# A change to a kernel

A Trainium2 kernel in raw Bass. Each change is traced through the code before it is run; then its result is given, and at the end why.

## The inputs

From the reference program:

~~~python
D_MODEL = 1024
BATCH = 1
SEQ = 256
DEPTH = 2
CHUNK = 64
Q_BLOCK = 128
EPS = 1e-6
N_EVEN = (DEPTH + 1) // 2
N_ODD = DEPTH // 2
A_HEADS = 8
A_NOPE = 64
A_ROPE = 32
A_V = 64
A_Q_LORA = 256
A_KV_LORA = 128
A_THETA = 10000.0
B_HEADS = 8
B_DH = 64
B_LEFT_CHUNKS = 8
B_BAND = B_LEFT_CHUNKS + 1
B_REL_CLIP = 128
EVEN_IN = A_Q_LORA + A_KV_LORA + A_ROPE + 3 * B_HEADS * B_DH
EVEN_MIX = A_HEADS * A_V + B_HEADS * B_DH
C_HEADS = 8
C_DH = 64
C_ROPE = C_DH // 4
ROPE_THETA = 500000.0
C_MIX = C_HEADS * 2 * C_DH
FF_DENSE = 2752
N_EXPERTS = 8
TOP_K = 2
FF_EXPERT = 3584
kernel_name = 'hybrid_mla_band_diffattn_moe_trunk'
_drawn_inputs = setup_inputs
def setup_inputs(seed: int = 0) -> dict:
    key = jax.random.key(seed)
    ks = iter(jax.random.split(key, 40))
    nrm = lambda shape, scale: jax.random.normal(next(ks), shape, jnp.float32) * scale
    gain = lambda shape: 1.0 + nrm(shape, 0.1)
    d = D_MODEL
    x = nrm((BATCH, SEQ, d), 1.0)
    positions = (jax.random.randint(next(ks), (BATCH, 1), 0, 8192, dtype=jnp.int32)
                 + jnp.arange(SEQ, dtype=jnp.int32)[None, :])
    return {
        'x': x,
        'positions': positions,
        'ev_norm_mix': gain((N_EVEN, d)),
        'ev_w_in': nrm((N_EVEN, d, EVEN_IN), d ** -0.5),
        'ev_g_cq': gain((N_EVEN, A_Q_LORA)),
        'ev_g_ckv': gain((N_EVEN, A_KV_LORA)),
        'ev_w_uq': nrm((N_EVEN, A_Q_LORA, A_HEADS, A_NOPE + A_ROPE), A_Q_LORA ** -0.5),
        'ev_w_ukv': nrm((N_EVEN, A_KV_LORA, A_HEADS, A_NOPE + A_V), A_KV_LORA ** -0.5),
        'ev_a_qnorm': gain((N_EVEN, A_NOPE + A_ROPE)),
        'ev_a_knorm': gain((N_EVEN, A_NOPE + A_ROPE)),
        'ev_b_qnorm': gain((N_EVEN, B_DH)),
        'ev_b_knorm': gain((N_EVEN, B_DH)),
        'ev_b_rel_bias': nrm((N_EVEN, B_HEADS, 2 * B_REL_CLIP + 1), 0.5),
        'ev_w_out': nrm((N_EVEN, EVEN_MIX, d), EVEN_MIX ** -0.5),
        'ev_norm_ff': gain((N_EVEN, d)),
        'ev_ff_gate': nrm((N_EVEN, d, FF_DENSE), d ** -0.5),
        'ev_ff_up': nrm((N_EVEN, d, FF_DENSE), d ** -0.5),
        'ev_ff_down': nrm((N_EVEN, FF_DENSE, d), FF_DENSE ** -0.5),
        'od_norm_mix': gain((N_ODD, d)),
        'od_w_qkv': nrm((N_ODD, d, 3 * C_MIX), d ** -0.5),
        'od_c_qnorm': gain((N_ODD, C_DH)),
        'od_c_knorm': gain((N_ODD, C_DH)),
        'od_lam_q1': nrm((N_ODD, C_DH), 0.1),
        'od_lam_k1': nrm((N_ODD, C_DH), 0.1),
        'od_lam_q2': nrm((N_ODD, C_DH), 0.1),
        'od_lam_k2': nrm((N_ODD, C_DH), 0.1),
        'od_c_subnorm': gain((N_ODD, 2 * C_DH)),
        'od_w_out': nrm((N_ODD, C_MIX, d), C_MIX ** -0.5),
        'od_norm_ff': gain((N_ODD, d)),
        'od_router': nrm((N_ODD, d, N_EXPERTS), d ** -0.5),
        'od_ex_gate': nrm((N_ODD, N_EXPERTS, d, FF_EXPERT), d ** -0.5),
        'od_ex_up': nrm((N_ODD, N_EXPERTS, d, FF_EXPERT), d ** -0.5),
        'od_ex_down': nrm((N_ODD, N_EXPERTS, FF_EXPERT, d), FF_EXPERT ** -0.5),
    }
def setup_inputs(seed=0):
    import zlib
    import numpy as np
    out = dict(_drawn_inputs(seed))
    spreads = {}
    factors = {'od_lam_k1': 8.0, 'od_lam_k2': 6.587}
    for name, (base, spread) in spreads.items():
        noise = np.random.default_rng([zlib.crc32(name.encode()), seed]).standard_normal(out[name].shape)
        drawn = base * np.exp(spread * noise) if base else spread * noise
        out[name] = __import__('jax').numpy.asarray(drawn.astype(out[name].dtype))
    for name, factor in factors.items():
        out[name] = (out[name] * factor).astype(out[name].dtype)
    return out
~~~

## The kernel

This version passes the check below. Parts that the changes do not touch are left out, as marked.

~~~python
import math
from contextlib import ExitStack
import numpy as np
import concourse.bass as bass
from concourse import mybir
F32 = mybir.dt.float32
F32R = mybir.dt.float32r
I32 = mybir.dt.int32
ALU = mybir.AluOpType
ACT = mybir.ActivationFunctionType
AX = mybir.AxisListType
P = 128
D = 1024
T = 256
TT = T // P
DC = D // P
# ... lines 17 to 19 left out
A_HEADS, A_NOPE, A_ROPE, A_V, A_QL, A_KVL = 8, 64, 32, 64, 256, 128
A_QK = A_NOPE + A_ROPE
B_HEADS, B_DH, B_CLIP = 8, 64, 128
EVEN_IN = A_QL + A_KVL + A_ROPE + 3 * B_HEADS * B_DH
O_CKV = A_QL
O_KR = O_CKV + A_KVL
O_BQ = O_KR + A_ROPE
O_BK = O_BQ + B_HEADS * B_DH
O_BV = O_BK + B_HEADS * B_DH
C_HEADS, C_DH, C_ROPE = 8, 64, 16
C_MIX = C_HEADS * 2 * C_DH
# ... lines 31 to 34 left out
N = 512
# ... lines 36 to 38 left out
FCH = -(-FF // N)
# ... lines 40 to 48 left out
G_AQ, G_AK, G_BQ, G_BK, G_CQ, G_CK, G_SUB = 35, 36, 37, 38, 39, 40, 41
G_ROWS = 42
# ... lines 51 to 83 left out
STREAM = weight_stream()
DENSE = len(STREAM)
EXPERT = expert_stream()
AT = {item: n for n, item in enumerate(STREAM)}
# ... lines 88 to 113 left out
def trunk(nc, w, out):
    with ExitStack() as ctx:
# ... lines 116 to 118 left out
        def sem(name):
            return ctx.enter_context(nc.semaphore(name))
# ... lines 121 to 124 left out
        xT_hi = sb("xT_hi", [P, DC, T], F32R)
        xT_lo = sb("xT_lo", [P, DC, T], F32R)
        hT_hi = sb("hT_hi", [P, 4, T], F32R)
        hT_lo = sb("hT_lo", [P, 4, T], F32R)
        xs = sb("xs", [P, TT, D])
        ident = sb("ident", [P, P])
# ... lines 131 to 138 left out
        gcol = sb("gcol", [P, G_ROWS])
# ... lines 140 to 156 left out
        psum_l = sb("psum_l", [P, 2 * C_HEADS, TT])
        rinv = sb("rinv", [P, 2 * C_HEADS, TT])
# ... lines 159 to 166 left out
        with ExitStack() as dense_stage:
            work = dense_stage.enter_context(nc.sbuf_tensor("work", [P, WORK], F32))
# ... lines 169 to 189 left out
        u0 = carve(work, 0, TT, EVEN_IN)
        qa = carve(work, 3904, TT, A_HEADS * A_QK)
        kva = carve(work, 5440, TT, A_HEADS * (A_NOPE + A_V))
        ka = carve(work, 7488, TT, A_HEADS * A_QK)
        bias = carve(work, 9024, B_HEADS, T)
        S0 = 7
        s0 = carve(work, 11072, S0, 384)
        qta, kta = carve(tail, 0, A_HEADS, T), carve(tail, 2048, A_HEADS, T)
        qtb, ktb = carve(tail, 4096, B_HEADS // 2, T), carve(tail, 5120, B_HEADS // 2, T)
        pt0 = carve(work, 7488, 2, 384)
# ... lines 200 to 213 left out
        u1 = carve(work, 0, TT, 3 * C_MIX)
# ... lines 215 to 219 left out
        pt1 = carve(work, C_MIX, 2, 384)
# ... lines 221 to 223 left out
        ps = ctx.enter_context(nc.psum_tensor("ps", [P, 8, N], F32))
# ... lines 225 to 240 left out
        unit_used = sem("unit_used")
# ... lines 242 to 289 left out
        max_ready = sem("max_ready")
        exp_done = sem("exp_done")
        diff_done = sem("diff_done")
        p_psum = sem("p_psum")
        p_turned = sem("p_turned")
        p_turned_mla = sem("p_turned_mla")
# ... lines 296 to 301 stand in the diff
        router_ready = sem("router_ready")
        h_ready = sem("h_ready")
        lam_sums = sem("lam_sums")
# ... lines 305 to 335 left out
        y_hi_ready = sem("y_hi_ready")
        y_lo_ready = sem("y_lo_ready")
        y_psum = sem("y_psum")
# ... lines 339 to 346 stand in the diff
            return slice(j % 2 * P, (j % 2 + 1) * P)
# ... lines 348 to 357 stand in the diff
        assert FF - (FCH - 1) * N <= 2 * P
        n_gains = 16
        n_rows = 9
        IN_J = -(-EVEN_IN // N)
        QKV_J = 3 * C_MIX // N
        def cols(j, total):
            return j * N, min(N, total - j * N)
        def blocks(bank, n=4):
            return ps[:, bank, 0:n * P].rearrange("p (a b) -> p a b", b=P)
        def quarter(f):
            half, t = divmod(f, 2)
            return t, half
        def gains(first, n, width):
            return gcol[:, first:first + n].unsqueeze(2).to_broadcast([P, n, width])
# ... lines 372 to 375 left out
        def _(sp):
            for t in range(TT):
                sp.dma_start(h[:, t, :], w["x"][0, t * P:(t + 1) * P, :]).then_inc(x_landed[t], 16)
            def other_gains():
                sp.wait_ge(gain_ones, 1)
                for first, name in ((G_FF0, "ev_norm_ff"), (G_MIX1, "od_norm_mix"), (G_FF1, "od_norm_ff")):
                    sp.dma_start(gain_rows[first:first + DC, :], w[name][0].rearrange("(k p) -> k p", p=P)).then_inc(gains_landed, 16)
                sp.dma_start(gain_rows[G_C:G_C + 2, :], w["ev_g_cq"][0].rearrange("(k p) -> k p", p=P)).then_inc(gains_landed, 16)
                sp.dma_start(gain_rows[G_C + 2:G_C + 3, :], w["ev_g_ckv"]).then_inc(gains_landed, 16)
                sp.dma_start(gain_rows[G_SUB:G_SUB + 1, :], w["od_c_subnorm"]).then_inc(gains_landed, 16)
# ... lines 386 to 476 left out
        def _(act):
            chain = [0]
            def link(ins):
                chain[0] += 1
                ins.then_inc(act_chain, 1)
                act.wait_ge(act_chain, chain[0])
# ... lines 483 to 494 left out
            def split_to(end):
                for n in range(done[0], min(end, DENSE)):
                    if n == 0:
                        act.wait_ge(first_landed, 16)
                        act.activation(w_hi[:, 0, 0:UNIT // 2], raw[:, 0, 0:UNIT // 2], ACT.Copy).then_inc(first_hi, 1)
                        act.wait_ge(landed[0], 16)
                        act.activation(w_hi[:, 0, UNIT // 2:UNIT], raw[:, 0, UNIT // 2:UNIT], ACT.Copy).then_inc(hi_ready, 1)
                        continue
                    act.wait_ge(landed[raw_of(n)], 16 * landings(n))
                    if n >= SPLIT:
                        act.wait_ge(unit_used, n - SPLIT + 1)
                    for r, a, m in pieces(n):
                        ins = act.activation(w_hi[0:r, n % SPLIT, a:a + m], raw[0:r, raw_of(n), a:a + m], ACT.Copy)
                    ins.then_inc(hi_ready, 1)
                done[0] = max(done[0], end)
# ... lines 510 to 525 left out
            def norm_roots(k):
                act.wait_ge(act_chain, chain[0])
                act.activation(root[:, 2 * k:2 * k + TT], ssq[:, 2 * k:2 * k + TT], ACT.Sqrt,
                               scale=1.0 / D, bias=eps[:, 0:1]).then_inc(root_ready, 1)
            def project(kind, layer, u, total, chunks):
                for j in chunks:
# ... lines 532 to 534 left out
                    if j == 0:
                        act.wait_ge(rstd_ready, 2 * layer + 1)
                    act.wait_ge(unit_used, n + 1)
                    act.activation(u[:, 0, a:a + m], ps[:, 4 + 2 * (j % 2), 0:m], ACT.Copy,
                                   scale=rstd[:, 4 * layer:4 * layer + 1]).then_inc(proj_act[layer], 1)
            def turn_q(f, dst, rows, col):
                act.wait_ge(qk_psum, f + 1)
                act.activation(dst, blocks(f % 4)[0:rows], ACT.Copy, scale=gcol[0:rows, col:col + 1]).then_inc(q_turned, 1)
            def exponentials(u, unit, s, slot):
                act.wait_ge(max_ready, unit + 1)
                act.activation(s[:, slot, 0:P], s[:, slot, 0:P], ACT.Exp, scale=-1.0,
                               bias=negmax[:, u, 0:1], accum_out=psum_l[:, u, 0:1])
                act.activation(s[:, slot, P:384], s[:, slot, P:384], ACT.Exp, scale=-1.0,
                               bias=negmax[:, u, 1:2], accum_out=psum_l[:, u, 1:2]).then_inc(exp_done, 1)
            def turn_p(head, pt):
                act.wait_ge(p_psum, head + 1)
# ... lines 551 to 563 stand in the diff
            norm_part(0, 1)
            split_to(1)
            norm_part(0, 2)
# ... lines 567 to 600 left out
            act.activation(rs[:, 32:48], ss[:, 32:48], ACT.Sqrt, scale=1.0 / A_ROPE, bias=eps[:, 0:1]).then_inc(a_roots, 1)
# ... lines 602 to 604 left out
            act.activation(sq_b, u0[:, :, O_BQ:O_BV], ACT.Square).then_inc(u_squared, 1)
            act.wait_ge(u_sums, 2)
            act.activation(rs[:, 48:80], ss[:, 48:80], ACT.Sqrt, scale=1.0 / B_DH, bias=eps[:, 0:1]).then_inc(u_roots, 1)
# ... lines 608 to 610 left out
                    turn_q(4 * t + 2 * half, qta[0:A_QK, 4 * half:4 * half + 4, t * P:(t + 1) * P], A_QK, G_AQ)
            for t in range(TT):
                turn_q(8 + 2 * t, qtb[:, :, t * P:(t + 1) * P], P, G_BQ)
# ... lines 614 to 628 stand in the diff
            norm_square(1, 0)
            norm_part(6, 1)
            norm_square(1, 1)
# ... lines 632 to 635 left out
            for j in range(FCH + 1):
                for t in range(TT):
                    if j < FCH:
                        split_to(AT["gate", j, t] + SPLIT + 1)
                    if j >= 1:
                        m = cols(j - 1, FF)[1]
                        whole, s = m // P, TT * (j - 1) + t
                        bank = LAST_BANK if j == FCH and t == 1 else 3
# ... lines 644 to 668 left out
            for m in range(2):
# ... lines 670 to 675 left out
                act.activation(part_groups(rs, m), part_groups(ss, m), ACT.Sqrt, scale=1.0 / C_DH, bias=eps[:, 0:1]).then_inc(u_roots, 1)
            project("qkv", 1, u1, 3 * C_MIX, range(4, QKV_J))
            for t in range(TT):
# ... lines 679 to 685 stand in the diff
                act.activation(half_heads(rs, half), half_heads(ss, half), ACT.Sqrt, scale=1.0 / (2 * C_DH), bias=eps[:, 0:1]).then_inc(o_roots, 1)
            for i in range(C_HEADS + TURN_LAG):
                if i < C_HEADS:
                    for m in range(2):
                        exponentials(2 * i + m, A_HEADS + B_HEADS + 2 * i + m, s1, (2 * i + m) % S1)
                if i == C_HEADS:
                    load_root_table()
                if i == C_HEADS + 1:
                    square_outputs(0)
# ... lines 695 to 704 stand in the diff
                act.wait_ge(landed[r], i * (16 * len(EXPERT) // RAW) + 16 * (DENSE_LANDINGS[r] + q // RAW + 1))
                act.wait_ge(unit_used, i * len(EXPERT) + DENSE + q - SPLIT + 1)
                act.activation(w_hi[:, (DENSE + q) % SPLIT, :], raw[:, r, :], ACT.Copy).then_inc(hi_ready, 1)
            def gathered_hi(p, half):
                act.wait_ge(gather_psum, 4 * p + 2 * half + 1)
                bank = GATHER_BANK[2 * half]
                act.activation(xT_hi[:, 4 * half:4 * half + 4, :], ps[:, bank:bank + 2, :].rearrange("p b (c n) -> p (b c) n", n=T),
                               ACT.Copy).then_inc(x_hi_ready, 1)
            def gathered_lo(p, half):
                act.wait_ge(gather_psum, 4 * p + 2 * half + 2)
                bank = GATHER_BANK[2 * half + 1]
                act.activation(xT_lo[:, 4 * half:4 * half + 4, :], ps[:, bank:bank + 2, :].rearrange("p b (c n) -> p (b c) n", n=T),
                               ACT.Copy).then_inc(x_lo_ready, 1)
# ... lines 718 to 729 left out
            def expert(i, even, p, begun, gathers):
                first = i * len(EXPERT) + DENSE
# ... lines 732 to 812 left out
        def _(dve):
            chain = [0]
            def link(ins):
                chain[0] += 1
                ins.then_inc(vec_chain, 1)
                dve.wait_ge(vec_chain, chain[0])
# ... lines 819 to 823 left out
            def split_to(end):
                for n in range(done[0], min(end, DENSE)):
                    dve.wait_ge(hi_ready, n + 1)
                    for r, a, m in pieces(n):
                        ins = dve.tensor_tensor(w_lo[0:r, n % SPLIT, a:a + m], raw[0:r, raw_of(n), a:a + m],
                                                w_hi[0:r, n % SPLIT, a:a + m].bitcast(F32), ALU.subtract)
                    ins.then_inc(lo_ready, 1)
                done[0] = max(done[0], end)
# ... lines 832 to 885 left out
            def copy_out(kind, layer, u, total, j):
# ... lines 887 to 889 left out
                dve.wait_ge(unit_used, AT[kind, j, 1] + 1)
                dve.tensor_scalar(u[:, 1, a:a + m], ps[:, 5 + 2 * (j % 2), 0:m], rstd[:, 4 * layer + 1:4 * layer + 2], None,
                                  ALU.mult).then_inc(proj_vec[layer], 1)
# ... lines 893 to 899 left out
            def turn_k(f, dst, rows, col):
                dve.wait_ge(qk_psum, f + 1)
                dve.tensor_scalar(dst, blocks(f % 4)[0:rows], gcol[0:rows, col:col + 1], None, ALU.mult).then_inc(k_turned, 1)
            def scores(u, unit, s, slot, factor, added, slot_head):
                dve.wait_ge(scores_psum, unit + 1)
# ... lines 905 to 911 stand in the diff
                dve.wait_ge(p_psum, head + 1)
# ... lines 913 to 929 stand in the diff
            norm_scale(0, G_MIX0, 0, 0)
            norm_scale(0, G_MIX0, 0, 1)
# ... lines 932 to 940 left out
            dve.tensor_copy(rel[:, 2 * B_CLIP + 1:384],
                            rel[:, 2 * B_CLIP:2 * B_CLIP + 1].to_broadcast([B_HEADS, 383 - 2 * B_CLIP])).then_inc(rel_extended, 1)
# ... lines 943 to 1036 left out
            dve.tensor_copy(kh[:, :, :, A_NOPE:A_QK], kr.unsqueeze(2).to_broadcast([P, TT, A_HEADS, A_ROPE])).then_inc(qk_normed, 1)
            dve.wait_ge(u_squared, 2)
            dve.tensor_reduce(ss[:, 48:80].rearrange("p (t g) -> p t g", t=TT),
                              sq_b.rearrange("p t (g d) -> p t g d", d=B_DH), AX.X, ALU.add).then_inc(u_sums, 1)
# ... lines 1041 to 1043 left out
            for t in range(TT):
                heads = u0[:, t, O_BQ:O_BV].rearrange("p (g d) -> p g d", d=B_DH)
                ins = dve.tensor_tensor(heads, heads, rs[:, 48 + 16 * t:64 + 16 * t].unsqueeze(2).to_broadcast([P, 16, B_DH]), ALU.mult)
            ins.then_inc(qk_normed, 1)
            turn_mla_keys(1)
# ... lines 1049 to 1084 stand in the diff
            for j in range(FCH + 1):
                for t in range(TT):
                    if j < FCH:
                        split_to(AT["gate", j, t] + SPLIT + 1)
                    if j >= 1:
                        m = cols(j - 1, FF)[1]
                        whole, s = m // P, TT * (j - 1) + t
                        bank = LAST_BANK if j == FCH and t == 1 else 3
# ... lines 1093 to 1097 left out
                        dve.tensor_tensor(hT_lo[v], blocks(bank, whole), hT_hi[v].bitcast(F32), ALU.subtract).then_inc(ff_hT, 1)
# ... lines 1099 to 1148 left out
            for i in range(C_HEADS + DIFF_LAG):
                if i < C_HEADS:
                    for m in range(2):
                        scores(2 * i + m, 16 + 2 * i + m, s1, (2 * i + m) % S1, C_DH ** -0.5, (mask[:, 0:P], mask[:, P:384]),
                               16 + i - S1 // 2 if i >= S1 // 2 else None)
                if i == C_HEADS // 2:
                    split_to(AT["out1", 0, 0] + 2)
# ... lines 1156 to 1162 stand in the diff
                dve.wait_ge(o_squared, half + 1)
                dve.tensor_reduce(half_heads(ss, half), squares, AX.X, ALU.add).then_inc(o_sums, 1)
                dve.wait_ge(o_roots, half + 1)
                link(dve.reciprocal(half_heads(rs, half), half_heads(rs, half)))
                r = half_heads(rs, half)
# ... lines 1168 to 1178 stand in the diff
                k = (DENSE + q) % SPLIT
                dve.tensor_tensor(w_lo[:, k, :], raw[:, raw_of(DENSE + q), :], w_hi[:, k, :].bitcast(F32),
                                  ALU.subtract).then_inc(lo_ready, 1)
# ... lines 1182 to 1365 left out
        def _(pe):
            def split(n):
                pe.wait_ge(lo_ready, n + 1)
                k = {"uq": 2, "ukv": 1, "out0": 2, "out1": 2, "down": 2}.get(STREAM[n][0], 4)
                m = pieces(n)[0][2] if len(pieces(n)) == 1 else 2 * D
                return [x[:, n % SPLIT, 0:m].rearrange("p (k n) -> p k n", k=k) for x in (w_hi, w_lo)]
            def product(out, x_hi, x_lo, hi, lo, start, stop):
                pe.matmul(out, x_hi, hi, start=start, stop=False)
                pe.matmul(out, x_hi, lo, start=False, stop=False)
                return pe.matmul(out, x_lo, hi, start=False, stop=stop)
# ... lines 1376 to 1385 left out
            def last_unit(stage, k, rows, x_hi, x_lo, hi, lo, stop):
                for f in range(4):
                    t, half = quarter(f)
                    tok, col = slice(t * P, (t + 1) * P), slice(half * N, (half + 1) * N)
                    for c, r in enumerate(rows):
                        ins = product(ps[:, 4 + TT * t + half, :], x_hi[0:r, c, tok], x_lo[0:r, c, tok], hi[0:r, c, col], lo[0:r, c, col],
                                      False, c == len(rows) - 1)
                    ins.then_inc(out_psum if f < 3 else unit_used, 1)
                    if f == 2:
                        norm_turn(k, 0)
                for f in range(1, 4):
                    norm_turn(k, f)
            def first_unit():
                for c in range(4):
# ... lines 1400 to 1403 left out
                    for t in range(TT):
                        if c == 0:
                            pe.wait_ge(xT_ready, t + 1)
                        tok, col = slice(t * P, (t + 1) * P), slice(c * N, (c + 1) * N)
                        ins = product(ps[:, 4 + t, :], xT_hi[:, c, tok], xT_lo[:, c, tok], w_hi[:, 0, col], w_lo[:, 0, col], c == 0, False)
                ins.then_inc(unit_used, 1)
            def project(layer, kind, total, k, chunks):
                for j in chunks:
                    m = cols(j, total)[1]
                    for u in range(2):
# ... lines 1414 to 1416 left out
                        hi, lo = split(AT[kind, j, u])
                        for t in range(TT):
# ... lines 1419 to 1424 left out
                            tok = slice(t * P, (t + 1) * P)
# ... lines 1426 to 1429 left out
                        ins.then_inc(unit_used, 1)
# ... lines 1431 to 1438 left out
            def turn_heads(f, src, rows):
                if f % 12 >= 4:
                    pe.wait_ge(k_turned if f % 2 else q_turned, f // 2 - 1)
                for n in range(4):
# ... lines 1443 to 1456 stand in the diff
                else:
                    pe.wait_ge(p_turned, head - A_HEADS + 1)
            def turn_p(head, ready, count, s, slot):
                pe.wait_ge(ready, count)
                if head >= 2:
                    wait_turned(head - 2)
# ... lines 1463 to 1501 stand in the diff
                            t, nn = divmod(n, 2)
                            tok, col = slice(t * P, (t + 1) * P), slice(nn * N, (nn + 1) * N)
                            ins = product(ps[:, 4 + n, :], xT_hi[:, k, tok], xT_lo[:, k, tok], hi[:, c, col], lo[:, c, col],
                                          k == 0, False)
                    ins.then_inc(unit_used, 1)
# ... lines 1507 to 1509 left out
            pe.transpose(ps[:, 7, 0:DC], gain_rows[0:DC, :], ident[0:DC, 0:DC]).then_inc(mix_turned, 1)
# ... lines 1511 to 1515 left out
            pe.transpose(ps[:, 3, 0:G_ROWS], gain_rows[:, :], ident[0:G_ROWS, 0:G_ROWS]).then_inc(gains_turned, 1)
            project(0, "in", EVEN_IN, 0, range(1, UP_AFTER))
            pe.wait_ge(c_ready, TT)
            hi, lo = split(AT["uq", 0, 0])
# ... lines 1520 to 1525 left out
            hi, lo = split(AT["ukv", 0, 0])
# ... lines 1527 to 1532 left out
            ins.then_inc(unit_used, 1)
# ... lines 1534 to 1541 left out
            for t in range(TT):
                for m, first in enumerate((O_BQ, O_BK)):
                    turn_heads(8 + 2 * t + m, lambda n: u0[:, t, first + n * P:first + (n + 1) * P], P)
# ... lines 1545 to 1551 stand in the diff
                    pair, m = divmod(i - A_HEADS, 2)
                    r = slice(m * B_DH, (m + 1) * B_DH)
                    scores(i, lambda t: qtb[r, pair, t * P:(t + 1) * P], lambda n: ktb[r, pair, 0:n])
# ... lines 1555 to 1569 stand in the diff
                for n in range(-(-m // P)):
                    k = min(P, m - n * P)
                    ins = pe.transpose(ps[0:k, bank, n * P:(n + 1) * P], prod[:, t, n * P:n * P + k], ident[:, :])
                ins.then_inc(ff_turned, 1)
            for j in range(FCH + 1):
                for part, kind in enumerate(("gate", "up")):
                    for u in range(2):
                        if j < FCH:
                            m = cols(j, FF)[1]
                            hi, lo = split(AT[kind, j, u])
                            for t in range(TT):
# ... lines 1581 to 1586 left out
                                tok = slice(t * P, (t + 1) * P)
# ... lines 1588 to 1596 left out
                if j >= 1:
                    pe.wait_ge(ff_hT, TT * j)
                    if j == FCH:
                        hi, lo = split(AT["qkv", 0, 0] - 1)
                        last_unit(1, 2, [min(P, FF - k * P) for k in range(4 * (j - 1), FK)], hT_hi, hT_lo, hi, lo, True)
                        break
                    for k in range(4 * (j - 1), min(4 * j, FK)):
                        if k % 2 == 0:
                            hi, lo = split(AT["down", j - 1, k % 4 // 2])
                        r = min(P, FF - k * P)
                        for n in range(4):
                            t, nn = divmod(n, 2)
                            tok, col = slice(t * P, (t + 1) * P), slice(nn * N, (nn + 1) * N)
# ... lines 1610 to 1626 left out
            for i in range(C_HEADS + VALUE_LAG):
                if i < C_HEADS:
                    for m in range(2):
                        r = slice(m * C_DH, (m + 1) * C_DH)
                        scores(16 + 2 * i + m, lambda t: qtc[r, i, t * P:(t + 1) * P], lambda n: ktc[r, i, 0:n])
# ... lines 1632 to 1642 stand in the diff
                pe.wait_ge(hT_copied, f + 1)
                for c in range(4 * half, 4 * half + 4):
                    ins = pe.matmul(ps[:, 4 + t, 0:E], hT[:, c, t * P:(t + 1) * P], router_g[:, c, :], start=(c == 0), stop=(c == DC - 1))
# ... lines 1646 to 1652 left out
            def gather(r, bank, width):
                part, half = (xg_hi, xg_lo)[r % 2], r // 2
                each = N // width
                for c in range(4):
                    at = slice(c % each * width, (c % each + 1) * width)
# ... lines 1658 to 1661 left out
            def scatter(i, count, odd):
                pe.wait_ge(selT_ready, count)
                for n in range(4):
                    nn, t = divmod(n, 2)
                    if t == 0:
                        pe.wait_ge(y_lo_ready, 2 * i + nn + 1)
                    tok, col = slice(t * P, (t + 1) * P), slice(nn * N, (nn + 1) * N)
# ... lines 1669 to 1675 left out
            def expert(i, even, p, begun, gathers, tok):
# ... lines 1677 to 1687 left out
                first = i * len(EXPERT) + DENSE
                for q, (kind, j, u) in enumerate(EXPERT):
# ... lines 1690 to 1696 left out
                    hi, lo = w_hi[:, k, :], w_lo[:, k, :]
                    if kind == "down":
                        last = j == ECH - 1 and u == 1
                        for c, nn in ([(0, 0), (1, 0), (0, 1), (1, 1)] if last else [(0, 0), (0, 1), (1, 0), (1, 1)]):
                            col = slice(c * D + nn * N, c * D + (nn + 1) * N)
# ... lines 1702 to 1705 left out
                    else:
                        bank = 2 * (j % 2) + (kind == "up")
# ... lines 1708 to 1711 left out
                        for c in range(4):
                            col = slice(c * N, (c + 1) * N)
# ... lines 1714 to 1800 left out
~~~

## The check

Each version is built for the chip and then run in the instruction-level simulator with its race detector on. The run must end, and the outputs must be finite and agree with the reference within bounds. A version can fail by a data race, a semaphore race, a deadlock, NaN or inf, wrong values, a read of memory that it has not written, or a refusal by the build. The simulator fills memory that was never written with NaN and refuses most reads of bytes that still belong to an earlier tile.

## Change 1, to the kernel above

~~~diff
--- before.py
+++ after.py
@@ -296,6 +296,10 @@
         pv_done = sem("pv_done")
         outputs_ready = sem("outputs_ready")
         y_ready = sem("y_ready")
+        head_out = sem("head_out")
+        chunk_psum = sem("chunk_psum")
+        chunk_hi = sem("chunk_hi")
+        chunk_ready = sem("chunk_ready")
         yT_psum = sem("yT_psum")
         yT_hi = sem("yT_hi")
         yT_ready = sem("yT_ready")
@@ -339,8 +343,11 @@
         scatter_psum = sem("scatter_psum")
         scatter_read = sem("scatter_read")
         stored = sem("stored")
-        SCORE_BANKS = (0, 1, 6)
+        SCORE_BANKS = ((0, 1), (0, 1, 6))
+        SPARE_COLS = 384
         DIFF_LAG, TURN_LAG, VALUE_LAG = 2, 3, 5
+        CHUNK_TURN, CHUNK_USE = VALUE_LAG + 2, VALUE_LAG + 4
+        STREAMED = DC - 2
         def part_groups(x, m):
             return x[:, 0:TT * 2 * C_GROUPS].rearrange("p (t g) -> p t g", t=TT)[:, :, m * C_GROUPS:(m + 1) * C_GROUPS]
         def side(j):
@@ -348,10 +355,15 @@
         def half_heads(x, half):
             return x[:, 0:TT * C_HEADS].rearrange("p (t g) -> p t g", t=TT)[:, :, half * C_HEADS // 2:(half + 1) * C_HEADS // 2]
         def score_bank(unit):
-            return SCORE_BANKS[unit % len(SCORE_BANKS)]
-        def output_bank(layer, n):
-            per, width = (2, 2 * C_DH) if layer else (4, A_V)
-            return 4 + n // per % 2, [t * per * width + n % per * width for t in range(TT)]
+            banks = SCORE_BANKS[unit // 16]
+            return banks[unit % 16 % len(banks)]
+        def output_bank(n):
+            return 4 + n // 2 % 2, [t * 4 * C_DH + n % 2 * 2 * C_DH for t in range(TT)]
+        def head_output(n):
+            return ps[:, 2 + n % 2, SPARE_COLS:SPARE_COLS + TT * A_V].rearrange("p (t d) -> p t d", t=TT)
+        turned_chunk = ps[:, 0:TT, SPARE_COLS:SPARE_COLS + P]
+        def chunk(x, c):
+            return x[:, c, :].rearrange("p (t n) -> p t n", t=TT)
         GATHER_BANK = (2, 0, 2, 0)
         FIRST_BANK = (2, 0, 4, 2)
         LAST_BANK = (4 * (FCH - 1) + 1) % 3
@@ -551,13 +563,15 @@
                 if head >= 2:
                     act.wait_ge(pv_done, head - 1)
                 act.activation(pt[:, head % 2, :], ps[:, 2 + head % 2, 0:384], ACT.Copy).then_inc(p_turned, 1)
-            def turn_y(layer, half):
+            def turn_y(half):
                 for t in range(TT):
                     f = 2 * half + t
-                    act.wait_ge(yT_psum, 4 * layer + f + 1)
-                    scale = 1.0 if layer == 0 else gcol[:, G_SUB:G_SUB + 1]
+                    act.wait_ge(yT_psum, f + 1)
                     act.activation(xT_hi[:, 4 * half:4 * half + 4, t * P:(t + 1) * P], blocks(f), ACT.Copy,
-                                   scale=scale).then_inc(yT_hi, 1)
+                                   scale=gcol[:, G_SUB:G_SUB + 1]).then_inc(yT_hi, 1)
+            def turn_chunk(c):
+                act.wait_ge(chunk_psum, c + 1)
+                act.activation(chunk(xT_hi, c), turned_chunk, ACT.Copy).then_inc(chunk_hi, 1)
             act.wait_ge(consts_ready, 1)
             load_root_table()
             norm_part(0, 0)
@@ -614,15 +628,18 @@
             act.wait_ge(lam_sums, 1)
             act.activation(lams[:, 2:4], lams[:, 0:2], ACT.Exp).then_inc(lam_exps, 1)
             out0 = AT["out0", 0, 0]
-            for i in range(A_HEADS + B_HEADS + TURN_LAG):
+            heads = A_HEADS + B_HEADS
+            for i in range(heads + CHUNK_TURN):
                 if i in (4, 7, 10):
                     split_to(out0 + i // 3)
-                if i < A_HEADS + B_HEADS:
+                if i < heads:
                     exponentials(i, i, s0, i % S0)
-                if i >= A_HEADS + TURN_LAG:
+                if A_HEADS + TURN_LAG <= i < heads + TURN_LAG:
                     turn_p(i - TURN_LAG, pt0)
-            turn_y(0, 0)
-            turn_y(0, 1)
+                if i > CHUNK_TURN and (i - CHUNK_TURN) % 2:
+                    turn_chunk((i - CHUNK_TURN) // 2)
+                if i == heads:
+                    split_to(out0 + 4)
             split_to(WIDE_FROM + SPLIT - 1)
             load_root_table()
             norm_part(6, 0)
@@ -679,7 +696,7 @@
                 for half in range(2):
                     turn_q(12 + 4 * t + 2 * half, qtc[:, 4 * half:4 * half + 4, t * P:(t + 1) * P], P, G_CQ)
             def square_outputs(half):
-                act.wait_ge(outputs_ready, 4 + 2 * half + 2)
+                act.wait_ge(outputs_ready, 2 * half + 2)
                 act.activation(sqo[:, :, half * N:(half + 1) * N], xs[:, :, half * N:(half + 1) * N], ACT.Square).then_inc(o_squared, 1)
             def output_roots(half):
                 act.wait_ge(o_sums, half + 1)
@@ -695,10 +712,10 @@
                 if i >= TURN_LAG:
                     turn_p(A_HEADS + B_HEADS + i - TURN_LAG, pt1)
             output_roots(0)
-            turn_y(1, 0)
+            turn_y(0)
             square_outputs(1)
             output_roots(1)
-            turn_y(1, 1)
+            turn_y(1)
             split_to(DENSE)
             def split_unit(i, q):
                 r = raw_of(DENSE + q)
@@ -905,7 +922,7 @@
                 if slot_head is not None:
                     dve.wait_ge(p_psum, slot_head + 1)
                 for t, (a, n) in enumerate(((0, P), (P, T))):
-                    ins = dve.tensor_tensor_reduce(out=s[:, slot, a:a + n], in0=ps[:, score_bank(unit % 16), a:a + n], in1=added[t],
+                    ins = dve.tensor_tensor_reduce(out=s[:, slot, a:a + n], in0=ps[:, score_bank(unit), a:a + n], in1=added[t],
                                                    scale=-factor, scalar=3e38, op0=ALU.add, op1=ALU.min, accum_out=negmax[:, u, t:t + 1])
                 ins.then_inc(max_ready, 1)
             def turn_p(head, pt):
@@ -913,17 +930,16 @@
                 if head >= 2:
                     dve.wait_ge(pv_done, head - 1)
                 dve.tensor_copy(pt[:, head % 2, :], ps[:, 2 + head % 2, 0:384]).then_inc(p_turned_mla, 1)
-            def low_y(layer, half):
+            def low_y(half):
                 for t in range(TT):
                     f = 2 * half + t
                     v = (slice(None), slice(4 * half, 4 * half + 4), slice(t * P, (t + 1) * P))
-                    dve.wait_ge(yT_hi, 4 * layer + f + 1)
-                    if layer == 0:
-                        ins = dve.tensor_tensor(xT_lo[v], blocks(f), xT_hi[v].bitcast(F32), ALU.subtract)
-                    else:
-                        ins = dve.scalar_tensor_tensor(out=xT_lo[v], in0=blocks(f), scalar=gcol[:, G_SUB:G_SUB + 1],
-                                                       in1=xT_hi[v].bitcast(F32), op0=ALU.mult, op1=ALU.subtract)
-                    ins.then_inc(yT_ready, 1)
+                    dve.wait_ge(yT_hi, f + 1)
+                    dve.scalar_tensor_tensor(out=xT_lo[v], in0=blocks(f), scalar=gcol[:, G_SUB:G_SUB + 1],
+                                             in1=xT_hi[v].bitcast(F32), op0=ALU.mult, op1=ALU.subtract).then_inc(yT_ready, 1)
+            def low_chunk(c):
+                dve.wait_ge(chunk_hi, c + 1)
+                dve.tensor_tensor(chunk(xT_lo, c), turned_chunk, chunk(xT_hi, c).bitcast(F32), ALU.subtract).then_inc(chunk_ready, 1)
             dve.wait_ge(mix_turned, 1)
             dve.tensor_copy(gcol[:, 0:DC], ps[:, 7, 0:DC]).then_inc(mix_ready, 1)
             dve.wait_ge(mix_ready, 1)
@@ -1049,36 +1065,45 @@
             project("in", 0, u0, EVEN_IN, range(UP_AFTER + 1, IN_J))
             for t in range(TT):
                 turn_k(8 + 2 * t + 1, ktb[:, :, t * P:(t + 1) * P], P, G_BK)
-            def head_outputs(layer, g):
-                per, width, step = (2, 2 * C_DH, 2) if layer else (4, A_V, 1)
-                first = g * per
-                dve.wait_ge(pv_done, 16 * layer + first + per)
-                if not layer:
-                    link(dve.reciprocal(rinv[:, first:first + per, :], psum_l[:, first:first + per, :]))
-                n = per * width
-                r = rinv[:, first * step:(first + per) * step, :].rearrange("p (k s) t -> p s t k", s=step)[:, 0]
-                bank = output_bank(layer, first)[0]
-                dve.tensor_tensor(xs[:, :, g * n:(g + 1) * n].rearrange("p t (k d) -> p t k d", d=width),
-                                  ps[:, bank, 0:TT * n].rearrange("p (t k d) -> p t k d", t=TT, d=width),
-                                  r.unsqueeze(3).to_broadcast([P, TT, per, width]), ALU.mult).then_inc(outputs_ready, 1)
+            def head_reciprocals(g):
+                dve.wait_ge(exp_done, 4 * g + 4)
+                link(dve.reciprocal(rinv[:, 4 * g:4 * g + 4, :], psum_l[:, 4 * g:4 * g + 4, :]))
+            def head_normed(n):
+                dve.wait_ge(pv_done, n + 1)
+                dve.tensor_tensor(xs[:, :, n * A_V:(n + 1) * A_V], head_output(n),
+                                  rinv[:, n, :].unsqueeze(2).to_broadcast([P, TT, A_V]), ALU.mult).then_inc(head_out, 1)
+            def head_outputs(g):
+                first, n = 2 * g, 4 * C_DH
+                dve.wait_ge(pv_done, 16 + first + 2)
+                r = rinv[:, 2 * first:2 * first + 4, :].rearrange("p (k s) t -> p s t k", s=2)[:, 0]
+                bank = output_bank(first)[0]
+                dve.tensor_tensor(xs[:, :, g * n:(g + 1) * n].rearrange("p t (k d) -> p t k d", k=2),
+                                  ps[:, bank, 0:TT * n].rearrange("p (t k d) -> p t k d", t=TT, k=2),
+                                  r.unsqueeze(3).to_broadcast([P, TT, 2, 2 * C_DH]), ALU.mult).then_inc(outputs_ready, 1)
             out0 = AT["out0", 0, 0]
-            for u in range(A_HEADS + B_HEADS):
+            heads = A_HEADS + B_HEADS
+            for u in range(heads + CHUNK_TURN + 1):
                 if u in (6, 9, 12):
                     split_to(out0 + u // 3 - 1)
-                if u < A_HEADS:
+                if u > VALUE_LAG and u % 4 == 1 and u // 4 <= heads // 4:
+                    head_reciprocals(u // 4 - 1)
+                if u >= heads:
+                    added = None
+                elif u < A_HEADS:
                     added, factor = (mask[:, 0:P], mask[:, P:384]), A_QK ** -0.5
                 else:
                     row = bias[:, u - A_HEADS, :]
                     added, factor = (row[:, P:T], row), B_DH ** -0.5
-                scores(u, u, s0, u % S0, factor, added, u - S0 if u >= S0 else None)
+                if u < heads:
+                    scores(u, u, s0, u % S0, factor, added, u - S0 if u >= S0 else None)
                 if TURN_LAG <= u < A_HEADS + TURN_LAG:
                     turn_p(u - TURN_LAG, pt0)
-                if u in (10, 14):
-                    head_outputs(0, (u - 10) // 4)
-            for g in (2, 3):
-                head_outputs(0, g)
-            low_y(0, 0)
-            low_y(0, 1)
+                if VALUE_LAG < u <= heads + VALUE_LAG:
+                    head_normed(u - VALUE_LAG - 1)
+                if u > CHUNK_TURN + 1 and (u - CHUNK_TURN) % 2 == 0:
+                    low_chunk((u - CHUNK_TURN) // 2 - 1)
+                if u == heads + 1:
+                    split_to(out0 + 4)
             split_to(WIDE_FROM + 1)
             add_and_norm(0, AT["out0", 0, DC // 2 - 1], 1, G_FF0, 6)
             split_to(WIDE_FROM + SPLIT)
@@ -1156,7 +1181,7 @@
                 if i >= DIFF_LAG:
                     difference(i - DIFF_LAG)
                 if i in (7, 9):
-                    head_outputs(1, (i - 7) // 2)
+                    head_outputs((i - 7) // 2)
             def output_norm(half):
                 heads = xs[:, :, half * N:(half + 1) * N].rearrange("p t (g d) -> p t g d", d=2 * C_DH)
                 squares = sqo[:, :, half * N:(half + 1) * N].rearrange("p t (g d) -> p t g d", d=2 * C_DH)
@@ -1168,11 +1193,11 @@
                 dve.tensor_tensor(heads, heads, r.unsqueeze(3).to_broadcast([P, TT, C_HEADS // 2, 2 * C_DH]), ALU.mult).then_inc(y_ready, 1)
             output_norm(0)
             for g in (2, 3):
-                head_outputs(1, g)
-            low_y(1, 0)
+                head_outputs(g)
+            low_y(0)
             split_to(AT["out1", 0, 0] + 3)
             output_norm(1)
-            low_y(1, 1)
+            low_y(1)
             split_to(DENSE)
             def split_unit(i, q):
                 dve.wait_ge(hi_ready, i * len(EXPERT) + DENSE + q + 1)
@@ -1443,14 +1468,15 @@
                     ins = pe.transpose(ps[0:rows, f % 4, n * P:(n + 1) * P], src(n), ident[:, :])
                 ins.then_inc(qk_psum, 1)
             def scores(unit, q, k):
-                if unit % 16 >= len(SCORE_BANKS):
-                    pe.wait_ge(max_ready, unit - len(SCORE_BANKS) + 1)
-                b = score_bank(unit % 16)
+                banks = len(SCORE_BANKS[unit // 16])
+                if unit % 16 >= banks:
+                    pe.wait_ge(max_ready, unit - banks + 1)
+                b = score_bank(unit)
                 pe.matmul(ps[:, b, 0:P], q(0), k(P), start=True, stop=True)
                 pe.matmul(ps[:, b, P:384], q(1), k(T), start=True, stop=True).then_inc(scores_psum, 1)
-            def keep_busy(count):
+            def keep_busy(count, x):
                 for n in range(count):
-                    pe.matmul(ps[:, 7, :], xT_hi[:, n, 0:P], xT_hi[:, 0:2, :].rearrange("p c n -> p (c n)"), start=True, stop=True)
+                    pe.matmul(ps[:, 7, :], x[:, n, 0:P], x[:, 0:2, :].rearrange("p c n -> p (c n)"), start=True, stop=True)
             def wait_turned(head):
                 if head < A_HEADS:
                     pe.wait_ge(p_turned_mla, head + 1)
@@ -1463,39 +1489,51 @@
                 for n in range(3):
                     ins = pe.transpose(ps[:, 2 + head % 2, n * P:(n + 1) * P], s[:, slot, n * P:(n + 1) * P], ident[:, :])
                 ins.then_inc(p_psum, 1)
-            def weigh_values(layer, n, pt, v, width):
-                head = 16 * layer + n
-                bank, at = output_bank(layer, n)
-                per = 2 if layer else 4
+            def weigh_values(head, out0, out1, pt, v):
                 wait_turned(head)
-                if n % per == 0 and n >= 2 * per:
-                    pe.wait_ge(outputs_ready, 4 * layer + n // per - 1)
                 p = pt[:, head % 2, :]
-                out0, out1 = (ps[:, bank, a:a + width] for a in at)
                 pe.matmul(out0, p[:, 0:P], v(0), start=True, stop=True)
                 pe.matmul(out1, p[:, P:2 * P], v(0), start=True, stop=False)
                 pe.matmul(out1, p[:, 2 * P:384], v(1), start=False, stop=True).then_inc(pv_done, 1)
-            def out_projection(layer):
+            def turn_chunk(c):
+                pe.wait_ge(head_out, 2 * c + 2)
+                if c:
+                    pe.wait_ge(chunk_ready, c)
+                for t in range(TT):
+                    ins = pe.transpose(turned_chunk[:, t, :], xs[:, t, c * P:(c + 1) * P], ident[:, :])
+                ins.then_inc(chunk_psum, 1)
+            def chunk_products(layer, c, tiles):
+                pe.wait_ge(chunk_ready, c + 1)
+                hi, lo = split(AT[f"out{layer}", 0, c // 2])
+                for t in tiles:
+                    for nn in range(2):
+                        tok, col = slice(t * P, (t + 1) * P), slice(nn * N, (nn + 1) * N)
+                        ins = product(ps[:, 4 + TT * t + nn, :], xT_hi[:, c, tok], xT_lo[:, c, tok], hi[:, c % 2, col], lo[:, c % 2, col],
+                                      c == 0, False)
+                if c % 2 and t == TT - 1:
+                    ins.then_inc(unit_used, 1)
+            def out_last(layer):
+                u = DC // 2 - 1
+                hi, lo = split(AT[f"out{layer}", 0, u])
+                last_unit(2 * layer, 2 * layer + 1, (P, P), xT_hi[:, 2 * u:2 * u + 2, :], xT_lo[:, 2 * u:2 * u + 2, :], hi, lo, True)
+            def out_projection():
                 def turn(half):
-                    if layer:
-                        pe.wait_ge(y_ready, half + 1)
-                    else:
-                        pe.wait_ge(outputs_ready, 2 * half + 2)
+                    pe.wait_ge(y_ready, half + 1)
                     for t in range(TT):
                         for n in range(4):
                             c = 4 * half + n
                             ins = pe.transpose(ps[:, 2 * half + t, n * P:(n + 1) * P], xs[:, t, c * P:(c + 1) * P], ident[:, :])
                         ins.then_inc(yT_psum, 1)
                 turn(0)
-                pe.wait_ge(outputs_ready, 4 * layer + 4)
+                pe.wait_ge(outputs_ready, 4)
                 for u in range(DC // 2):
                     if u == 1:
                         turn(1)
-                    pe.wait_ge(yT_ready, 4 * layer + 2 * (u // 2) + 2)
-                    hi, lo = split(AT[f"out{layer}", 0, u])
+                    pe.wait_ge(yT_ready, 2 * (u // 2) + 2)
                     if u == DC // 2 - 1:
-                        last_unit(2 * layer, 2 * layer + 1, (P, P), xT_hi[:, 2 * u:2 * u + 2, :], xT_lo[:, 2 * u:2 * u + 2, :], hi, lo, True)
+                        out_last(1)
                         break
+                    hi, lo = split(AT["out1", 0, u])
                     for c in range(2):
                         k = 2 * u + c
                         for n in range(4):
@@ -1545,7 +1583,7 @@
             pe.wait_ge(q_turned, 6)
             pe.wait_ge(k_turned, 6)
             heads = A_HEADS + B_HEADS
-            for i in range(heads + VALUE_LAG):
+            for i in range(heads + CHUNK_TURN):
                 if i < A_HEADS:
                     scores(i, lambda t: qta[0:A_QK, i, t * P:(t + 1) * P], lambda n: kta[0:A_QK, i, 0:n])
                 elif i < heads:
@@ -1555,15 +1593,25 @@
                 if TURN_LAG <= i < heads + TURN_LAG:
                     n = i - TURN_LAG
                     turn_p(n, exp_done, n + 1, s0, n % S0)
-                keep_busy(2)
-                if i >= VALUE_LAG:
+                c, t = divmod(i - CHUNK_USE - 1, 2)
+                if c < 0:
+                    keep_busy(2, hT_hi)
+                elif c < STREAMED:
+                    chunk_products(0, c, [t])
+                if VALUE_LAG <= i < heads + VALUE_LAG:
                     n = i - VALUE_LAG
+                    if n >= 2:
+                        pe.wait_ge(head_out, n - 1)
+                    out0, out1 = (head_output(n)[:, t, :] for t in range(TT))
                     if n < A_HEADS:
-                        weigh_values(0, n, pt0, lambda t: kva[:, t, n * P + A_NOPE:(n + 1) * P], A_V)
+                        weigh_values(n, out0, out1, pt0, lambda t: kva[:, t, n * P + A_NOPE:(n + 1) * P])
                     else:
                         c = O_BV + (n - A_HEADS) * B_DH
-                        weigh_values(0, n, pt0, lambda t: u0[:, t, c:c + B_DH], B_DH)
-            out_projection(0)
+                        weigh_values(n, out0, out1, pt0, lambda t: u0[:, t, c:c + B_DH])
+                if i > CHUNK_TURN and (i - CHUNK_TURN) % 2:
+                    turn_chunk((i - CHUNK_TURN) // 2)
+            pe.wait_ge(chunk_ready, DC)
+            out_last(0)
             def turn_hidden(j, t, bank):
                 m = cols(j, FF)[1]
                 pe.wait_ge(ff_prod, TT * j + t + 1)
@@ -1632,11 +1680,15 @@
                 if TURN_LAG <= i < C_HEADS + TURN_LAG:
                     n = i - TURN_LAG
                     turn_p(16 + n, diff_done, n + 1, s1, 2 * n % S1)
-                keep_busy(2)
+                keep_busy(2, xT_hi)
                 if i >= VALUE_LAG:
                     n = i - VALUE_LAG
-                    weigh_values(1, n, pt1, lambda t: u1[:, t, 2 * C_MIX + n * P:2 * C_MIX + (n + 1) * P], 2 * C_DH)
-            out_projection(1)
+                    if n % 2 == 0 and n >= 4:
+                        pe.wait_ge(outputs_ready, n // 2 - 1)
+                    bank, at = output_bank(n)
+                    out0, out1 = (ps[:, bank, a:a + 2 * C_DH] for a in at)
+                    weigh_values(16 + n, out0, out1, pt1, lambda t: u1[:, t, 2 * C_MIX + n * P:2 * C_MIX + (n + 1) * P])
+            out_projection()
             pe.wait_ge(router_ready, 1)
             for f in range(4):
                 t, half = quarter(f)
~~~

### Trace

1. The hunks, in order.
- Semaphores `head_out`, `chunk_psum`, `chunk_hi` and `chunk_ready` are added.
- `SCORE_BANKS` becomes per layer: (0, 1) for layer 0 and (0, 1, 6) for layer 1. `CHUNK_TURN` = 7, `CHUNK_USE` = 9, `STREAMED` = 6.
- `head_output(n)` takes columns 384:512 of bank 2 + n % 2. `turned_chunk` takes the same columns of banks 0 and 1. `output_bank` serves layer 1 only.
- ACT: `turn_y` loses its layer argument, `turn_chunk` is new, the head loop runs to 23 trips, and the layer-1 `outputs_ready` count is rebased.
- DVE: `scores` passes the full unit, and `low_chunk`, `head_reciprocals` and `head_normed` are new. The loop runs 24 trips and `head_outputs` is layer 1 only.
- PE: bank waits by layer, `keep_busy(count, x)`, `weigh_values` with explicit outputs, `turn_chunk`, `chunk_products`, `out_last`, a layer-1 `out_projection`, and both head loops.

2. Score banks. With two banks, `pe.wait_ge(max_ready, unit - banks + 1)` at unit 2 asks for 1, so unit 0 has been read from bank 0. At unit 15 it asks for 14, so unit 13 has been read from bank 1. Layer 1 starts at unit 16, index 0 of three banks; unit 19 asks for 17. The score columns agree between writer and reader.

3. Accumulation bits. `chunk_products` accumulates in banks 4 to 7 over many trips. Does another `start=True` land there? At i = 9, `divmod(-1, 2)` gives c = -1, so `keep_busy(2, hT_hi)` still writes bank 7. At i = 10, c = 0 and t = 0, and keep_busy has stopped. Bank 7 is first started at i = 11 (t = 1, nn = 1). Layer-0 scores use banks 0 and 1, and p and head outputs use banks 2 and 3. In `weigh_values`, `out1` is started and finished by consecutive PE matmuls. No group is cleared while open.

4. Chunk handshake, chunk 0. PE `turn_chunk(0)` at i = 8 asks for `head_out` 2, met by `head_normed(1)` at u = 7. ACT turns it at i = 8. `low_chunk(0)` is at u = 9, since (9 - 7) // 2 - 1 = 0. PE uses it at i = 10.
Middle: chunk 3 is turned at i = 14 after `head_out` 8 (head 7, u = 13), lowered at u = 15 and used at i = 16 and 17.
Last: chunk 7 is turned at i = 22 and lowered at u = 23; `low_chunk` includes u = 23 because the DVE loop has 24 trips.
Chunk 5 is used at i = 20 and 21; i = 22 gives c = 6, which is not streamed. `out_last` takes chunks 6 and 7 after `chunk_ready` 8. No cycle appears.

5. Weight units. `chunk_products` increments `unit_used` at odd c with t = 1, so units 0, 1 and 2 count once each, and `out_last` counts the fourth through `last_unit`. ACT splits through out0 + 3 at i = 16, and DVE at u = 17. PE first needs unit 3 after the head loop. The counts agree with the old four.

6. Reciprocals. Who writes `rinv` before `head_normed(n)` reads `rinv[:, n, :]`? The call is
`if u > VALUE_LAG and u % 4 == 1 and u // 4 <= heads // 4: head_reciprocals(u // 4 - 1)`.
`VALUE_LAG` is 5 and `heads // 4` is 4. The values with u % 4 == 1 are 1, 5, 9, 13, 17 and 21.
u = 1 fails u > 5. u = 5 also fails, because 5 > 5 is false. u = 9 gives g = 1 (heads 4 to 7), u = 13 gives g = 2, and u = 17 gives g = 3. u = 21 fails 5 <= 4.
Thus `head_reciprocals(0)` is never called, and `rinv[:, 0:4, :]` is not written by this loop.

7. The consumer. `if VALUE_LAG < u <= heads + VALUE_LAG: head_normed(u - VALUE_LAG - 1)` first runs at u = 6 with n = 0. It waits `pv_done` 1, then multiplies `head_output(0)` by `rinv[:, 0, :]`. Heads 1, 2 and 3 follow at u = 7, 8 and 9. `head_reciprocals(1)` precedes `head_normed(4)` at u = 10, so only the first group is missing.
Could an earlier write cover it? The removed `head_outputs(0, 0)` held the reciprocal for group 0 and the new code puts the work in `head_reciprocals`. `psum_l` for heads 0 to 3 is only formed in this loop. No printed line before u = 6 writes `rinv`, and an omitted preset would still give wrong heads. The bytes are unwritten, and `xs[:, :, 0:256]`, then chunks 0 and 1, and all layer-0 outputs depend on them.

8. Bank sharing. At i = 5, PE transposes head 2 into bank 2, then `weigh_values(0)` writes columns 384 and up of the same bank. It waits `p_turned_mla` 1 only, while DVE `turn_p(2)` reads bank 2 at u = 5. Does anything order the two? `p_psum` 3 orders DVE after the transposes; `keep_busy` writes bank 7 and holds no wait. They are unordered. The Trainium skill's PSUM page says a TensorE write and a VectorE access to one bank and quadrant collide even at disjoint columns. Similarly, PE scores in banks 0 and 1 can meet ACT reading `turned_chunk`. This is a possible overlap whose occurrence depends on timing.

9. `keep_busy(2, hT_hi)` reads chunks 0 and 1 of `hT_hi`. The lines that would fill it before attention are left out, so that read cannot be judged. Its products are never read from bank 7 before the restart in step 3.

10. Layer 1. `square_outputs` waits 2 and 4, matching four `head_outputs` increments. `weigh_values(16 + n, ...)` waits `outputs_ready` 1 at n = 4 and 2 at n = 6. `yT` counts restart from 1, since layer 0 no longer increments them. These agree.

11. Ranking. The missing group-0 reciprocal holds on every schedule: `head_normed(0)` reads `rinv` bytes that nothing has written. The bank overlap of step 8 could be reported a little sooner if the detector judges whole banks, but it depends on the schedule. The forecast is a failure by reading never-written memory.

Verdict before the run: it reads memory that it has not written, or goes out of bounds (chance of passing: 3 in 100).

### Result

The version failed with a data race.

~~~text
PsumBankConflict: PSUM bank conflict (core 0): DVE READ(ps) and the earlier PE WRITE(ps) both use PSUM bank 2, partitions 0-31, and nothing orders them: the earlier instruction is PE instruction #351 and engine DVE is only synchronized with PE instructions through #346.
Prior Instruction I-6497 :  PE Matmult out=[dt.float32@ps_set+1280:[[4096, 128], [1, 128]]] in=[dt.float32@ident_set:[[128, 128], [1, 128]], dt.float32@work_set+12864:[[13760, 128], [1, 128]]] start_tensor_calc=True stop_tensor_calc=True is_transpose=True tile_size=(128, 128) tile_position=(0, 0)  update:S[p_psum]++1
Current Instruction I-3870 : DVE TensorTensor wait:S[pv_done]>=1 out=[dt.float32@xs_set:[[2048, 128], [1024, 2], [1, 64]]] in=[dt.float32@ps_set+1408:[[4096, 128], [1, 128]], dt.float32@rinv_set:[[32, 128], [1, 2], [0, 64]]] op=AluOpType.mult  update:S[head_out]++1
~~~

## Trying a fix

DVE's read at `ps` offset 1408 is bank 2, column 384: `head_normed(0)`, waiting `pv_done` 1. PE's write at 1280, from slot 4 of `s0`, is the last transpose of head 4, issued at i = 7. It waits only `exp_done` 5 and `p_turned_mla` 3, so neither waits for the other. The change put head outputs beside p. The transpose must wait for `head_out` n - 3. From head 8 ACT's copy also meets DVE's read, so `head_normed` takes `p_turned`. Banks 0 and 1 carry the same slip: `turn_chunk` needs the trip's score read finished, and the next score needs `chunk_ready`, so `low_chunk` must precede that trip's `scores`. With scores and p in two banks each and, from i = 11 on, `chunk_products` in all of banks 4 to 7, no bank is free from then on to move either tenant. Step 6's missing reciprocal is mended with `>=`.

~~~diff
--- before.py
+++ after.py
@@ -1071,4 +1071,6 @@
             def head_normed(n):
                 dve.wait_ge(pv_done, n + 1)
+                if A_HEADS <= n + 2 < A_HEADS + B_HEADS:
+                    dve.wait_ge(p_turned, n + 3 - A_HEADS)
                 dve.tensor_tensor(xs[:, :, n * A_V:(n + 1) * A_V], head_output(n),
                                   rinv[:, n, :].unsqueeze(2).to_broadcast([P, TT, A_V]), ALU.mult).then_inc(head_out, 1)
@@ -1086,5 +1088,7 @@
                 if u in (6, 9, 12):
                     split_to(out0 + u // 3 - 1)
-                if u > VALUE_LAG and u % 4 == 1 and u // 4 <= heads // 4:
+                if u > CHUNK_TURN + 1 and (u - CHUNK_TURN) % 2 == 0:
+                    low_chunk((u - CHUNK_TURN) // 2 - 1)
+                if u >= VALUE_LAG and u % 4 == 1 and u // 4 <= heads // 4:
                     head_reciprocals(u // 4 - 1)
                 if u >= heads:
@@ -1101,6 +1105,4 @@
                 if VALUE_LAG < u <= heads + VALUE_LAG:
                     head_normed(u - VALUE_LAG - 1)
-                if u > CHUNK_TURN + 1 and (u - CHUNK_TURN) % 2 == 0:
-                    low_chunk((u - CHUNK_TURN) // 2 - 1)
                 if u == heads + 1:
                     split_to(out0 + 4)
@@ -1498,4 +1500,5 @@
             def turn_chunk(c):
                 pe.wait_ge(head_out, 2 * c + 2)
+                pe.wait_ge(max_ready, min(2 * c + CHUNK_TURN + 2, A_HEADS + B_HEADS))
                 if c:
                     pe.wait_ge(chunk_ready, c)
@@ -1585,4 +1588,6 @@
             heads = A_HEADS + B_HEADS
             for i in range(heads + CHUNK_TURN):
+                if i > CHUNK_TURN + 1 and (i - CHUNK_TURN) % 2 == 0:
+                    pe.wait_ge(chunk_ready, (i - CHUNK_TURN) // 2)
                 if i < A_HEADS:
                     scores(i, lambda t: qta[0:A_QK, i, t * P:(t + 1) * P], lambda n: kta[0:A_QK, i, 0:n])
@@ -1593,4 +1598,6 @@
                 if TURN_LAG <= i < heads + TURN_LAG:
                     n = i - TURN_LAG
+                    if n >= 4:
+                        pe.wait_ge(head_out, n - 3)
                     turn_p(n, exp_done, n + 1, s0, n % S0)
                 c, t = divmod(i - CHUNK_USE - 1, 2)
~~~

Each tenant of banks 0 to 3 now finishes before another engine enters. `head_normed(n - 4)` stands in an earlier DVE trip than the transpose that waits for it. `low_chunk(0)` opens u = 9 and depends on PE and ACT trip 8, so the wait before score 9 closes no cycle. `head_reciprocals(0)` now runs at u = 5. The remaining risks are a miscounted wait and the left-out lines, chiefly what fills `hT_hi`; a pass is likelier than not. Chance of passing: 83 in 100.

The patched version passed the check.

The run confirms that the six edits together pass the check; the patched version was not run on a chip. The patch cures the fault and keeps all that the change set out to do. It gives up overlap: scores wait for `low_chunk`, transposes for `head_normed`. The hunks for `p_turned`, banks 0 and 1 and the reciprocal were not tested alone.

## Why change 1 failed

The Trainium skill's PSUM page gives the rule that decides the case: a TensorE write and a VectorE read of one bank and quadrant collide, disjoint columns included. A chip would be harmed if the two overlap.

Before the change, layer 0's head outputs lay in banks 4 and 5, so only the transposes and the copies out of them used banks 2 and 3. `wait_turned(head - 2)` was then order enough.

The trace in hindsight. Step 8 had the right rule and bank but the wrong pair. It said `weigh_values(0)` and DVE `turn_p(2)` "are unordered". The printed `dve.wait_ge(pv_done, head - 1)` makes `turn_p(2)` wait for `weigh_values(0)`, so that pair is ordered. The step never tested the new reader `head_normed(0)` against the next writer of its bank.

Step 11 then ranked the conflict as merely possible. Missing ordering shows in the printed waits, and the detector reports it as such.

Step 6 stands: `head_reciprocals(0)` is never called in the failing version. The patched version has no such fault, since `u >= VALUE_LAG` admits u = 5. The unwritten read was not reported: the conflict stopped the run at the very instruction that reads `rinv` for head 0. Step 8's suspicion about `turned_chunk` and the score banks agrees with the printed waits, but no run reported it before the patch ordered those banks too.

To carry over. When a result is packed into spare columns of a PSUM bank that another pipeline stage still uses, pair each new access with the accesses that other engines make to the same bank and quadrant, reads against reads included, and find the wait that orders each pair; a wait that orders only the accesses to the other columns does not order the new pair.
